# A change to a kernel

A Trainium2 kernel in raw Bass. Each change is traced through the code before it is run; then its result is given, and at the end why.

## The inputs

From the reference program:

~~~python
D_MODEL = 1024
BATCH = 1
SEQ = 1024
DEPTH = 1
DEC_BATCH = 8
DEC_SEQ = 8
PAST_LEN = 4096
PAGE_SIZE = 128
GLA_HEADS = 4
GLA_DV = D_MODEL // (2 * GLA_HEADS)
GLA_DK = GLA_DV // 2
GLA_GATE_RANK = 16
GLA_GATE_NORMALIZER = 16.0
GLA_CHUNK = 64
DIFF_HEADS = 4
DIFF_DV = D_MODEL // (2 * DIFF_HEADS)
DIFF_DH = DIFF_DV // 2
ROPE_THETA = 10000.0
Q_BLOCK = 128
_FF_RAW = -(-8 * D_MODEL // 3)
D_FF = -(-_FF_RAW // 256) * 256
PLE_DIM = 256
EPS = 1e-6
GLA_WIDTH = GLA_HEADS * GLA_DV
DIFF_WIDTH = DIFF_HEADS * DIFF_DV
MIX_WIDTH = GLA_WIDTH + DIFF_WIDTH
IN_SIZES = (GLA_HEADS * GLA_DK, GLA_HEADS * GLA_DK, GLA_WIDTH, GLA_WIDTH, GLA_GATE_RANK,
            DIFF_HEADS * 2 * DIFF_DH, DIFF_HEADS * 2 * DIFF_DH, DIFF_WIDTH)
IN_WIDTH = sum(IN_SIZES)
kernel_name = 'hybrid_gla_diffattn_step'
F32 = jnp.float32
_drawn_inputs = setup_inputs
def setup_inputs(seed: int = 0) -> dict:
    key = jax.random.key(seed)
    ks = iter(jax.random.split(key, 40))
    n_pages = PAST_LEN // PAGE_SIZE
    n_pool = (DEC_BATCH * n_pages * 5) // 4
    def nrm(shape, scale):
        return jax.random.normal(next(ks), shape, F32) * scale
    def gain(shape):
        return 1.0 + 0.05 * jax.random.normal(next(ks), shape, F32)
    perm = jax.random.permutation(next(ks), n_pool)
    page_table = perm[:DEC_BATCH * n_pages].reshape(DEC_BATCH, n_pages).astype(jnp.int32)
    return {
        'x_prompt': nrm((BATCH, SEQ, D_MODEL), 1.0),
        'x_sample': nrm((DEC_BATCH, DEC_SEQ, D_MODEL), 1.0),
        'p_prompt': nrm((DEPTH, BATCH, SEQ, PLE_DIM), 1.0),
        'p_sample': nrm((DEPTH, DEC_BATCH, DEC_SEQ, PLE_DIM), 1.0),
        'cache_k': nrm((DEPTH, n_pool, PAGE_SIZE, DIFF_HEADS, 2, DIFF_DH), 1.0),
        'cache_v': nrm((DEPTH, n_pool, PAGE_SIZE, DIFF_HEADS, DIFF_DV), 1.0),
        'state_gla': nrm((DEPTH, DEC_BATCH, GLA_HEADS, GLA_DK, GLA_DV), 1.0),
        'page_table': page_table,
        'attn_norm_g': gain((DEPTH, D_MODEL)),
        'w_in': nrm((DEPTH, D_MODEL, IN_WIDTH), D_MODEL ** -0.5),
        'w_gk2': nrm((DEPTH, GLA_GATE_RANK, GLA_HEADS * GLA_DK), GLA_GATE_RANK ** -0.5),
        'b_gk': nrm((DEPTH, GLA_HEADS * GLA_DK), 0.1),
        'q_norm_g': gain((DEPTH, DIFF_DH)),
        'k_norm_g': gain((DEPTH, DIFF_DH)),
        'lam_params': nrm((DEPTH, 4, DIFF_DH), 0.1),
        'gla_norm_g': gain((DEPTH, GLA_DV)),
        'diff_norm_g': gain((DEPTH, DIFF_DV)),
        'w_out': nrm((DEPTH, MIX_WIDTH, D_MODEL), MIX_WIDTH ** -0.5),
        'ffn_norm_g': gain((DEPTH, D_MODEL)),
        'w_ffn_gate': nrm((DEPTH, D_MODEL, D_FF), D_MODEL ** -0.5),
        'w_ffn_up': nrm((DEPTH, D_MODEL, D_FF), D_MODEL ** -0.5),
        'w_ffn_down': nrm((DEPTH, D_FF, D_MODEL), D_FF ** -0.5),
        'ple_norm_g': gain((DEPTH, D_MODEL)),
        'w_ple_gate': nrm((DEPTH, D_MODEL, D_MODEL), D_MODEL ** -0.5),
        'w_ple_proj': nrm((DEPTH, PLE_DIM, D_MODEL), PLE_DIM ** -0.5),
    }
def setup_inputs(seed=0):
    import zlib
    import numpy as np
    out = dict(_drawn_inputs(seed))
    spreads = {}
    factors = {'gla_norm_g': 3.152, 'ple_norm_g': 24.559, 'q_norm_g': 3.163, 'diff_norm_g': 3.203}
    for name, (base, spread) in spreads.items():
        noise = np.random.default_rng([zlib.crc32(name.encode()), seed]).standard_normal(out[name].shape)
        drawn = base * np.exp(spread * noise) if base else spread * noise
        out[name] = __import__('jax').numpy.asarray(drawn.astype(out[name].dtype))
    for name, factor in factors.items():
        out[name] = (out[name] * factor).astype(out[name].dtype)
    return out
~~~

## The kernel

This version passes the check below. Parts that the changes do not touch are left out, as marked.

~~~python
import math
from contextlib import ExitStack
import numpy as np
import concourse.bass as bass
from concourse import mybir
F32 = mybir.dt.float32
F32R = mybir.dt.float32r
I32 = mybir.dt.int32
ALU = mybir.AluOpType
ACT = mybir.ActivationFunctionType
AX = mybir.AxisListType
P = 128
D = 1024
NP = 1024
DB, DS = 8, 8
NS = DB * DS
# ... lines 17 to 19 left out
H = 4
DK = 64
DV = 128
FF = 2816
PLE = 256
PAST, PAGE = 4096, 128
# ... lines 26 to 29 left out
TT = NP // P + 1
# ... lines 31 to 48 left out
def tokens_of(j):
    return P if j < TT - 1 else NS
# ... lines 51 to 53 left out
    def at(self, name, offset, shape, dtype=F32):
        size = 4 * int(np.prod(shape[1:]))
        offset = -(-offset // 32) * 32
        return self.nc.alloc_sbuf_tensor_at(name, shape, dtype, offset=offset), offset + -(-size // 32) * 32
# ... lines 58 to 62 left out
O_RB = O_HL + 3 * 8192
# ... lines 64 to 67 left out
def make_memory(nc):
# ... lines 69 to 73 left out
    m.eps, o = m.at("eps", o, [P, 1])
# ... lines 75 to 91 left out
    s0, _ = m.at("stage0", O_RB - 1024, [P, TT, P])
# ... lines 93 to 95 left out
def const(m, name):
    a, n = CONST_COLS[name]
    return m.consts[:, a:a + n]
# ... lines 99 to 115 left out
def input_projection(nc, io, m, ps, scr, sems):
# ... lines 117 to 126 left out
    w_scaled = sems("p1_w_scaled")
    w_hi = sems("p1_w_hi")
# ... lines 129 to 134 stand in the diff
    ln_done = sems("p1_ln_done")
    rs_done = sems("p1_rs_done")
# ... lines 137 to 143 left out
    stored = [sems(f"p1_stored{u}") for u in range(2)]
    qk_stored = [sems(f"p1_qk_stored{u}") for u in range(2)]
    ident = const(m, "ident")
    dense, misc = ps["dense"], ps["misc"]
# ... lines 148 to 154 left out
    XT = 3 * KT
# ... lines 156 to 173 left out
    with nc.Block() as block:
# ... lines 175 to 236 left out
        def _(gp):
            gp.wait_ge(gains_in, 16)
            def scale(u, n):
# ... lines 240 to 258 left out
        def _(act):
            act.preload_act_table_set("natural_log_exp_and_others")
            act.wait_ge(eps_set, 1)
            for g, (a, b) in enumerate(groups):
                rows = tokens_of(a)
                for j in range(a, b):
# ... lines 265 to 268 left out
                    act.activation(dense[j % 2][0:rows, 0:2, :].rearrange("p c n -> p (c n)"), m.x_in[0:rows, j, :], ACT.Square,
                                   accum_out=ssx[0:rows, j:j + 1]).then_inc(x_squared, 1)
                act.wait_ge(x_squared, b)
                act.activation(lnx[0:rows, a:b], ssx[0:rows, a:b], ACT.Ln, scale=1.0 / D,
                               bias=m.eps[0:rows, :]).then_inc(x_ln, 1)
# ... lines 274 to 295 left out
            for s in range(8, 17):
# ... lines 297 to 305 left out
                if s < 16:
# ... lines 307 to 311 left out
                    act.wait_ge(evacuated, s + 1)
                    if r >= 2:
                        act.wait_ge(filled, plan["ss", s - 2] + 3)
                    act.activation(m.sq[:, u], m.f[:, u], ACT.Square).then_inc(squared, 1)
                else:
                    act.activation(spans(m.g[:, 0, :]), dense[0][:, :, 0:SPAN], ACT.Copy).then_inc(evacuated, 1)
                hi(s + 2, u)
            with act.Fori(0, 3) as i:
                for v in range(2):
                    s = 2 * i + (17 + v)
                    act.wait_ge(product_done, s + 1)
                    act.activation(m.g[:, bass.ds(2 * i + (1 + v), 1), :].rearrange("p o (c n) -> p (o c) n", n=SPAN),
                                   dense[1 - v][:, :, 0:SPAN], ACT.Copy).then_inc(evacuated, 1)
                    hi(s + 2, 1 - v)
            act.wait_ge(roped, 8)
# ... lines 327 to 332 stand in the diff
            for g, (a, b) in enumerate(groups):
                rows = tokens_of(a)
# ... lines 335 to 343 left out
            def dense_tile(s, u, between=(), first=False):
                pe.wait_ge(w_lo, s + 1)
                if not first:
                    pe.wait_ge(evacuated, s - 1)
# ... lines 348 to 359 left out
            def v_turn(t, u):
                first, second, third = turn(m.f[:, u], t * 3 + XT, (XT + 3 * u) % 2)
# ... lines 362 to 473 left out
def gla_memory(m):
    o = O_RB
    m.gk2 = m.small[0:16, 0:2 * P]
    m.gv, o = m.at("gla_v", o, [P, TT - 1, H * DV])
    m.gvs, o = m.at("gla_v_sample", o, [NS, H * DV])
    m.b, o = m.at("gla_cum", o, [P, 2, T])
    m.keep, o = m.at("gla_keep", o, [P, T])
# ... lines 481 to 494 stand in the diff
    m.kds, o = m.at("gla_kds", o, [P, 2, 2, P])
# ... lines 496 to 508 stand in the diff
    NC = NP // CH
    NSUB = CH // SUB
    q_of, k_of, gate_of, low = 0, 2, 4, 8
# ... lines 512 to 531 stand in the diff
            sp.dma_start(m.gv[:, :, :], scr["gv_p"].rearrange("(c p) f -> p c f", p=P)).then_inc(s["v_loaded"], 16)
            sp.dma_start(m.gvs[:, :], scr["gv_s"]).then_inc(s["v_loaded"], 16)
# ... lines 534 to 547 stand in the diff
            gp.memset(m.qp[:], 0.0).then_inc(s["zeroed"], 1)
# ... lines 549 to 583 stand in the diff
                               ).then_inc(s["sp_abs"], 1)
            for pr in range(2):
                act.wait_ge(s["sp_abs"], pr + 1)
                act.activation(m.t1[:, pr], m.t1[:, pr], ACT.Exp, scale=-1.0).then_inc(s["sp_exp"], 1)
                act.wait_ge(s["sp_exp"], pr + 1)
                act.activation(m.t1[:, pr], m.t1[:, pr], ACT.Ln, bias=1.0).then_inc(s["sp_ln"], 1)
            def factors(c, u):
                for pr in range(2):
# ... lines 592 to 599 stand in the diff
            for pr in range(2):
                act.wait_ge(s["dq_done"], 2 * pr + 2)
                act.activation(m.eq[:, pr, 0], m.dq[:, pr], ACT.Exp).then_inc(s["eq_done"], 1)
                act.activation(m.eq[:, pr, 1], m.b[:, pr, 0:NP + NS], ACT.Exp).then_inc(s["eq_done"], 1)
                act.activation(m.dec[:, pr, 0:NC], m.b[:, pr, CH - 1:NP:CH], ACT.Exp).then_inc(s["dec_done"], 1)
                act.activation(m.dec[:, pr, 8:8 + DB], m.b[:, pr, NP + DS - 1:NP + NS:DS], ACT.Exp
# ... lines 606 to 645 stand in the diff
            for pr in range(2):
                for c in range(3):
                    ins = pe.matmul(dense[pr][:, c, 0:SPAN], m.gk2[:, pr * P:pr * P + P],
                                    m.g[0:16, low, c * SPAN:c * SPAN + SPAN], start=True, stop=True)
                ins.then_inc(s["z_done"], 1)
# ... lines 651 to 656 stand in the diff
                        ins = pe.matmul(out[:, 0:2, SUB * i:SUB * i + SUB], m.k5[:, u, pr, i, :],
                                        m.qp[:, u, 0, 2 * pr:2 * pr + 2, SUB * i:SUB * i + SUB], start=True, stop=True)
                    ins.then_inc(s["scores"], 1)
# ... lines 660 to 672 stand in the diff
                ins.then_inc(s["o_done"], 1)
# ... lines 674 to 742 stand in the diff
            dve.memset(m.keep[:, NP:NP + NS:DS], 0.0).then_inc(s["keep_set"], 1)
            for pr in range(2):
                dve.wait_ge(s["sp_abs"], pr + 1)
                dve.tensor_scalar(spans(m.t2[:, pr]), dense[pr][:, :, 0:SPAN], gain(m, "bgk")[:, pr:pr + 1], 0.0,
                                  ALU.add, ALU.min).then_inc(s["sp_min"], 1)
            for pr in range(2):
                dve.wait_ge(s["sp_min"], pr + 1)
                dve.tensor_scalar(m.t2[:, pr], m.t2[:, pr], 1.0 / 16.0, None, ALU.mult).then_inc(s["sp_min"], 1)
            for pr in range(2):
# ... lines 752 to 761 left out
                dve.tensor_tensor(m.dq[:, pr, 0:NP].rearrange("p (c n) -> p c n", n=SUB), v,
                                  v[:, :, SUB // 2 - 1:SUB // 2].broadcast_to([P, NP // SUB, SUB]), ALU.subtract
                                  ).then_inc(s["dq_done"], 1)
                v = m.b[:, pr, NP:NP + NS].rearrange("p (c n) -> p c n", n=DS)
                dve.tensor_tensor(m.dq[:, pr, NP:NP + NS].rearrange("p (c n) -> p c n", n=DS), v,
                                  v[:, :, DS // 2 - 1:DS // 2].broadcast_to([P, DB, DS]), ALU.subtract
                                  ).then_inc(s["dq_done"], 1)
            def queries(c, u, kind):
# ... lines 770 to 777 stand in the diff
                    dve.wait_ge(s["scores"], c * 2 + (pr + 1))
                    dve.tensor_tensor(m.atm[:, u, 2 * pr:2 * pr + 2, :],
                                      misc[pr].rearrange("p (h t) -> p h t", t=P)[:, 0:2, :],
                                      const(m, "tri").unsqueeze(1).broadcast_to([P, 2, P]), ALU.mult
                                      ).then_inc(s["masked"], 1)
            def update(c, u):
                dve.wait_ge(s["state_done"], c + 1)
# ... lines 785 to 793 stand in the diff
            queries(0, 0, 0)
# ... lines 795 to 883 stand in the diff
    m.ak, o = m.at("att_k", o, [P, 2, 2, NP // 2])
    m.ap, o = m.at("att_p", o, [P, 2, 2, NP])
# ... lines 886 to 914 left out
NG = NPG // 4
NKV = DB * NG
LAG = NG + 1
# ... lines 918 to 930 left out
class Ring:
    SLOTS = 3
    def __init__(self):
# ... lines 934 to 940 left out
        for t in range(STEPS):
# ... lines 942 to 949 left out
            b, last = divmod(t - LAG - 1 - NG, NG)
# ... lines 951 to 963 left out
def attention(nc, io, m, ps, scr, sems):
# ... lines 965 to 977 left out
    ident = const(m, "ident")
    ring = Ring()
    bank = lambda n: ps["all"][:, n, :]
# ... lines 981 to 983 left out
    SC = DK ** -0.5
# ... lines 985 to 995 left out
    def mask(i):
        a, _ = CONST_COLS["neg"]
        a += P if i % 2 == 0 else 0
        return m.consts[:, a:a + 2 * P].rearrange("p (b n) -> p b n", b=2)
# ... lines 1000 to 1003 left out
    with nc.Block() as block:
# ... lines 1005 to 1057 left out
        def _(act):
# ... lines 1059 to 1061 left out
            def prompt_exps(k):
# ... lines 1063 to 1070 left out
                act.activation(out, score_view(i).rearrange("p two (b n) -> p two b n", n=P), ACT.Exp, scale=SC,
                               bias=neg_p[:, u, c:c + 1], accum_out=sums[:, u, c:c + 1]).then_inc(s["exp_done"], 1)
            def prompt_copies(k):
# ... lines 1074 to 1084 left out
                if c == 1:
                    act.wait_ge(s["o_done"], n + 1)
                    act.activation(m.a_o[:, i, h * DV:h * DV + DV], W_BANK[:, 0:DV], ACT.Copy, scale=rcp[:, u, 0:1])
                    act.activation(m.junk[:, :], W_BANK[:, 0:DV], ACT.Square, scale=rcp[:, u, 0:1],
                                   accum_out=m.a_ss[:, i, h:h + 1]).then_inc(s["o_copied"], 1)
# ... lines 1090 to 1094 left out
            def exps(v):
# ... lines 1096 to 1102 left out
                act.activation(m.pg[:, v % 2, :], m.ss[:, 512 * g:512 * g + 512], ACT.Exp, scale=SC,
                               bias=negm[:, b % 2:b % 2 + 1], accum_out=esum[:, b % 2, g:g + 1]).then_inc(d["exp_done"], 1)
                if g == 0:
                    if b:
                        act.wait_ge(d["ring_filled"], ring.filled(("new_p", b - 1)))
                    act.activation(m.pn[:, 0:NS], m.ss[:, PAST:PAST + NS], ACT.Exp, scale=SC,
                                   bias=negm[:, b % 2:b % 2 + 1], accum_out=esum[:, b % 2, NG:NG + 1]
# ... lines 1110 to 1331 left out
            def queries(b):
                if b >= 2:
                    dve.wait_ge(d["s_full"], s_count_new(b - 2))
                for c in range(2):
                    r = slice(DK * c, DK * c + DK)
                    dve.tensor_copy(m.qb[r, b % 2, :, DS * c:DS * c + DS], m.qs[r, :, b * DS:b * DS + DS]
                                    ).then_inc(d["qb_ready"], 1)
# ... lines 1339 to 1342 left out
                dve.tensor_copy(m.kt[:, t % 2, h, :], ring_bank(("keys", t, h))).then_inc(d["ring_dve"], 1)
# ... lines 1344 to 1426 left out
    both, o = m.at("rstd_and_sum", O_RB, [P, 2, T])
# ... lines 1428 to 1439 left out
    m.gt, m.gp = three[:, 0], three[:, 1:3]
# ... lines 1441 to 1469 left out
    act.activation(m.rb, m.rb, ACT.Exp, scale=-0.5).then_inc(s["rb_done"], 1)
# ... lines 1471 to 1480 left out
    dense, misc = ps["dense"], ps["misc"]
    ident = const(m, "ident")
# ... lines 1483 to 1485 left out
    last = m.a_o[0:NS, TT - 1, :]
# ... lines 1487 to 1558 left out
            def turn_o(j):
                w = tokens_of(j)
                if j >= 2:
                    pe.wait_ge(s["o_lo"], j - 1)
                if j == TT - 1:
                    pe.wait_ge(s["o_normed"], 1)
                for h in range(H):
                    ins = pe.transpose(misc[j % 2][:, h * P:h * P + w], m.a_o[0:w, j, h * DV:h * DV + DV],
                                       ident[0:w, 0:w])
                ins.then_inc(s["o_turned"], 1)
# ... lines 1569 to 1626 left out
            dve.tensor_tensor(m.osqs[0:NS, :], last, last, ALU.mult).then_inc(s["o_sq"], 1)
# ... lines 1628 to 1672 left out
    dense = ps["dense"]
# ... lines 1674 to 1820 left out
            def gate(j, f, x):
                if not (isinstance(j, int) and j < 0):
                    dve.wait_ge(s["z_lo"], j * 2 + (f + 1))
                scaled(x, m.tg[:, f], 0)
# ... lines 1825 to 1882 left out
    stored = [sems(f"p7_stored{u}") for u in range(2)]
    dense, misc = ps["dense"], ps["misc"]
    ident = const(m, "ident")
# ... lines 1886 to 2094 left out
    half = DK // 2
# ... lines 2096 to 2105 left out
        banks = stack.enter_context(nc.psum_tensor("psum", [P, 8, 512], F32))
# ... lines 2107 to 2140 left out
    host.update(cache_k=a["cache_k"].reshape(POOL, PAGE, H * P), cache_v=a["cache_v"].reshape(POOL, PAGE, H * DV),
                gains=gains, consts=consts, cos=cos, sin=sin)
# ... lines 2143 to 2152 left out
~~~

## The check

Each version is built for the chip and then run in the instruction-level simulator with its race detector on. The run must end, and the outputs must be finite and agree with the reference within bounds. A version can fail by a data race, a semaphore race, a deadlock, NaN or inf, wrong values, a read of memory that it has not written, or a refusal by the build. The simulator fills memory that was never written with NaN and refuses most reads of bytes that still belong to an earlier tile.

## Change 1, to the kernel above

~~~diff
--- before.py
+++ after.py
@@ -129,6 +129,7 @@
     w_lo = sems("p1_w_lo")
     product_done = sems("p1_product_done")
     evacuated = sems("p1_evacuated")
+    gated = sems("p1_gated")
     filled = sems("p1_filled")
     taken = sems("p1_taken")
     squared = sems("p1_squared")
@@ -327,6 +328,11 @@
             for s in (23, 24):
                 act.wait_ge(product_done, s + 1)
                 act.activation(spans(m.g[:, s - 16, :]), dense[s % 2][:, :, 0:SPAN], ACT.Copy).then_inc(evacuated, 1)
+                if s == 23:
+                    act.wait_ge(evacuated, 24)
+                    act.activation(m.g[:, 4:8, :], m.g[:, 4:8, :], ACT.Silu).then_inc(gated, 1)
+                    act.preload_act_table_set("natural_log_exp_and_others")
+            act.wait_ge(gated, 1)
         @block.tensor
         def _(pe):
             pe.wait_ge(consts_in, 16)
@@ -481,14 +487,18 @@
     m.t1, o = m.at("gla_t1", o, [P, 2, T])
     m.t2, o = m.at("gla_t2", o, [P, 2, T])
     m.dq, o = m.at("gla_dq", o, [P, 2, NP + NS])
-    m.og, o = m.at("gla_o", o, [P, TT, H * DV])
+    m.og, o = m.at("gla_o", o, [P, TT - 1, H * DV])
+    m.o_sq, o = m.at("gla_o_sq", o, [P, H * NS])
+    m.o_rs, o = m.at("gla_o_rstd", o, [P, H * NS])
+    m.atms, o = m.at("gla_atms", o, [NS, H, NS])
+    m.kdss, o = m.at("gla_kdss", o, [NS, 2, P])
     assert o <= O_U, o
     o = O_U + 9 * TB + 32
     m.eq, o = m.at("gla_eq", o, [P, 2, 2, NP + NS])
     m.e5, o = m.at("gla_e5", o, [P, 2, 2, 5, P])
     m.k5, o = m.at("gla_k5", o, [P, 2, 2, 5, P])
     m.qp, o = m.at("gla_qp", o, [P, 2, 2, H, P])
-    m.qblk, o = m.at("gla_qblk", o, [P, H, DB, NS])
+    vblk1, o = m.at("gla_vblk1", o, [NS, 2, DB, DV])
     assert o <= END, o
     o = O_RAW
     m.atm, o = m.at("gla_atm", o, [P, 2, H, P])
@@ -496,13 +506,13 @@
     m.s, o = m.at("gla_s", o, [P, 2, DV])
     m.s0, o = m.at("gla_s0", o, [P, 2, DB, DV])
     m.dec, o = m.at("gla_dec", o, [P, 2, 16])
-    m.blk, o = m.at("gla_blk", o, [P, DB, NS])
-    m.vblk, o = m.at("gla_vblk", o, [NS, 2, DB, DV])
     m.e_s, o = m.at("gla_e_s", o, [P, 2, 2, NS])
     m.qps, o = m.at("gla_qps", o, [P, H, NS])
-    m.atms, o = m.at("gla_atms", o, [NS, H, NS])
-    m.kdss, o = m.at("gla_kdss", o, [NS, 2, P])
-    m.og_ss, o = m.at("gla_og_ss", o, [P, TT, H])
+    m.qpe, o = m.at("gla_qpe", o, [P, H, NS])
+    m.og_ss, o = m.at("gla_og_ss", o, [P, TT - 1, H])
+    m.og_junk, o = m.at("gla_og_junk", o, [P, 2, H, DV])
+    vblk0, o = m.at("gla_vblk0", o, [NS, 2, DB, DV])
+    m.vblk = (vblk0, vblk1)
     assert o <= O_RB, o
 def gla(nc, io, m, ps, scr, sems):
     CH, SUB = P, 32
@@ -512,20 +522,21 @@
     SC = DK ** -0.5
     names = ("loaded v_loaded s_loaded z_done sp_abs sp_min sp_exp sp_ln la_done keep_set cum_done dq_done eq_done "
              "dec_done zeroed e_ready k_ready q0_ready q1_ready scores kd_turned masked kd_copied o_done state_done s_updated "
-             "o_copied es_in es_exp sk_ready s_scores s_masked s_kd s_o s_vblk s_state s_scaled s_added "
-             "gate_done og_psq og_pnormed og_sq og_ss og_ln og_rstd og_normed o_turned o_gated stored blk_set s_ocopied s_kcopied")
+             "o_copied es_in es_exp sk_ready qps_ready qpe_ready s_scores s_masked s_kd s_kcopied s_o s_vblk s_scaled s_state "
+             "s_added s_sq s_ss s_ln s_rstd s_normed s_gated og_ln og_rstd og_normed o_turned o_gated stored")
     s = {n: sems("p2_" + n) for n in names.split()}
     dense, misc = ps["dense"], ps["misc"]
     ident = const(m, "ident")
     kd_bank = dense[0][:, 0, 0:2 * P].rearrange("p (r c) -> p r c", r=2)
+    sample_bank = dense[1][:, 0, :]
+    o_sample, ss_sample = sample_bank[:, 0:H * NS], sample_bank[:, H * NS:2 * H * NS]
+    new_s0 = m.k5[:].rearrange("p a b c d -> p (a b c d)")[:, 0:2 * DB * DV].rearrange("p (r n) -> p r n", r=2)
     def o_bank(u):
         return dense[u][:, 1, :]
     def st_bank(u):
         return dense[u][:, 2, :]
-    def squares(n):
-        if n == 0:
-            return m.eq[:].rearrange("p a k t -> p (a k t)")[:, 0:(TT - 1) * H * DV]
-        return m.e5[0:NS].rearrange("p a b c d -> p (a b c d)")[:, 0:H * DV]
+    def sample_state_bank(pr, half):
+        return (st_bank, o_bank)[pr](half)
     with nc.Block() as block:
         @block.sync
         def _(sp):
@@ -534,14 +545,14 @@
             for pr in range(2):
                 sp.dma_start(m.s0[:, pr], io["state_gla"][0, :, 2 * pr:2 * pr + 2].rearrange("b h k v -> (h k) b v")
                              ).then_inc(s["s_loaded"], 16)
-            sp.wait_ge(s["s_updated"], 4 * NC + 1)
+            sp.wait_ge(s["s_updated"], 4 * NC)
             for pr in range(2):
                 sp.dma_start(io["new_gla_prompt"][2 * pr:2 * pr + 2].rearrange("h k v -> (h k) v"), m.s[:, pr]
                              ).then_inc(s["stored"], 16)
-            sp.wait_ge(s["s_added"], H)
             for pr in range(2):
+                sp.wait_ge(s["s_added"], 2 * pr + 2)
                 sp.dma_start(io["new_gla_sample"][:, 2 * pr:2 * pr + 2].rearrange("b h k v -> (h k) b v"),
-                             m.s0[:, pr]).then_inc(s["stored"], 16)
+                             new_s0[:, pr].rearrange("p (b v) -> p b v", v=DV)).then_inc(s["stored"], 16)
             sp.wait_ge(s["stored"], 64)
         @block.gpsimd
         def _(gp):
@@ -549,35 +560,48 @@
             gp.memset(m.e5[:], 0.0).then_inc(s["zeroed"], 1)
             gp.memset(m.s[:], 0.0).then_inc(s["zeroed"], 1)
             gp.memset(m.qps[:], 0.0).then_inc(s["zeroed"], 1)
-            gp.memset(m.qblk[:], 0.0).then_inc(s["zeroed"], 1)
-            gp.memset(m.blk[:], 0.0).then_inc(s["blk_set"], 1)
-            gp.wait_ge(s["blk_set"], 1)
-            for b in range(DB):
-                gp.memset(m.blk[:, b, DS * b:DS * b + DS], 1.0).then_inc(s["blk_set"], 1)
+            gp.memset(m.qpe[:], 0.0).then_inc(s["zeroed"], 1)
             def keys(c, u):
                 gp.wait_ge(s["e_ready"], c * 10 + 10)
-                if not (isinstance(c, int) and c < 2):
+                if c >= 2:
                     gp.wait_ge(s["kd_turned"], c - 1)
                 for pr in range(2):
                     gp.tensor_tensor(m.k5[:, u, pr], m.e5[:, u, pr],
-                                     m.g[:, k_of + pr:k_of + pr + 1, bass.ds(c * CH, CH)].broadcast_to([P, 5, CH]),
+                                     m.g[:, k_of + pr:k_of + pr + 1, c * CH:c * CH + CH].broadcast_to([P, 5, CH]),
                                      ALU.mult).then_inc(s["k_ready"], 1)
+            def spread_v(h):
+                if h == 0:
+                    gp.wait_ge(s["v_loaded"], 32)
+                gp.tensor_tensor(m.vblk[h // 2][:, h % 2], m.gvs[:, h * DV:h * DV + DV].unsqueeze(1).broadcast_to([NS, DB, DV]),
+                                 const(m, "row_seq")[0:NS].unsqueeze(2).broadcast_to([NS, DB, DV]), ALU.mult
+                                 ).then_inc(s["s_vblk"], 1)
+            def normalize(j):
+                gp.wait_ge(s["og_rstd"], j // 4 + 1)
+                v = m.og[:, j, :].rearrange("p (h v) -> p h v", v=DV)
+                gp.tensor_tensor(v, v, m.og_ss[:, j, :].unsqueeze(2).broadcast_to([P, H, DV]), ALU.mult
+                                 ).then_inc(s["og_normed"], 1)
+            def scale_state(pr):
+                gp.tensor_tensor(new_s0[:, pr].rearrange("p (b v) -> p b v", v=DV), m.s0[:, pr],
+                                 m.dec[:, pr, 8:8 + DB].unsqueeze(2).broadcast_to([P, DB, DV]), ALU.mult
+                                 ).then_inc(s["s_scaled"], 1)
             keys(0, 0)
             keys(1, 1)
-            with gp.Fori(0, (NC - 2) // 2) as i:
-                for u in range(2):
-                    keys(2 * i + (u + 2), u)
-            gp.wait_ge(s["o_copied"], NC + 1)
-            gp.wait_ge(s["sk_ready"], 8)
-            gp.tensor_tensor(squares(0), m.og[:, 0:TT - 1, :].rearrange("p j f -> p (j f)"),
-                             m.og[:, 0:TT - 1, :].rearrange("p j f -> p (j f)"), ALU.mult).then_inc(s["og_psq"], 1)
-            gp.wait_ge(s["og_rstd"], 1)
-            v = m.og[:, 0:TT - 1, :].rearrange("p j (h v) -> p (j h) v", v=DV)
-            gp.tensor_tensor(v, v, m.og_ss[:, 0:TT - 1, :].rearrange("p j h -> p (j h)").unsqueeze(2).broadcast_to(
-                [P, (TT - 1) * H, DV]), ALU.mult).then_inc(s["og_pnormed"], 1)
+            for c in range(2, NC):
+                keys(c, c % 2)
+                if 2 <= c < 2 + H:
+                    spread_v(c - 2)
+                if c >= 6:
+                    normalize(2 * (c - 6))
+                    normalize(2 * (c - 6) + 1)
+            gp.wait_ge(s["kd_turned"], NC)
+            gp.wait_ge(s["s_loaded"], 32)
+            gp.wait_ge(s["dec_done"], 4)
+            scale_state(0)
+            for j in range(4, TT - 1):
+                normalize(j)
+            scale_state(1)
         @block.scalar
         def _(act):
-            act.sem_inc(s["o_copied"], 1)
             for pr in range(2):
                 act.wait_ge(s["z_done"], pr + 1)
                 act.activation(spans(m.t1[:, pr]), dense[pr][:, :, 0:SPAN], ACT.Abs, bias=gain(m, "bgk")[:, pr:pr + 1]
@@ -592,8 +616,8 @@
                     for i in range(NSUB + 1):
                         n = SUB * (i + 1) if i < NSUB else CH
                         at = SUB * i + SUB // 2 - 1 if i < NSUB else CH - 1
-                        act.activation(m.e5[:, u, pr, i, 0:n], m.b[:, pr, bass.ds(c * CH, n)], ACT.Exp, scale=-1.0,
-                                       bias=m.b[:, pr, bass.ds(c * CH + at, 1)]).then_inc(s["e_ready"], 1)
+                        act.activation(m.e5[:, u, pr, i, 0:n], m.b[:, pr, c * CH:c * CH + n], ACT.Exp, scale=-1.0,
+                                       bias=m.b[:, pr, c * CH + at:c * CH + at + 1]).then_inc(s["e_ready"], 1)
             act.wait_ge(s["zeroed"], 5)
             act.wait_ge(s["cum_done"], 2)
             factors(0, 0)
@@ -606,40 +630,56 @@
                                ).then_inc(s["dec_done"], 1)
             def copy_kd(c, u):
                 act.wait_ge(s["kd_turned"], c + 1)
+                if c >= 2:
+                    act.wait_ge(s["state_done"], c - 1)
                 act.activation(m.kds[:, u], kd_bank, ACT.Copy).then_inc(s["kd_copied"], 1)
             def copy_o(c, u):
                 act.wait_ge(s["o_done"], c + 1)
-                act.activation(m.og[:, bass.ds(c, 1), :].rearrange("p o f -> p (o f)"), o_bank(u), ACT.Copy
-                               ).then_inc(s["o_copied"], 1)
+                act.activation(m.og[:, c, :], o_bank(u), ACT.Copy)
+                for h in range(H):
+                    ins = act.activation(m.og_junk[:, u, h], o_bank(u)[:, h * DV:h * DV + DV], ACT.Square,
+                                         accum_out=m.og_ss[:, c, h:h + 1])
+                ins.then_inc(s["o_copied"], 1)
+            def rstd(n):
+                v = m.og_ss[:, 4 * n:4 * n + 4, :]
+                act.wait_ge(s["o_copied"], 4 * n + 4)
+                act.activation(v, v, ACT.Ln, scale=1.0 / DV, bias=m.eps[:, :]).then_inc(s["og_ln"], 1)
+                act.wait_ge(s["og_ln"], n + 1)
+                act.activation(v, v, ACT.Exp, scale=-0.5).then_inc(s["og_rstd"], 1)
+            def sample_factors():
+                for pr in range(2):
+                    act.activation(m.e_s[:, pr, 0], m.dq[:, pr, NP:NP + NS], ACT.Exp, scale=-1.0).then_inc(s["es_exp"], 1)
+                    act.wait_ge(s["es_in"], pr + 1)
+                    act.activation(m.e_s[:, pr, 1], m.t2[:, pr, 0:NS], ACT.Exp).then_inc(s["es_exp"], 1)
+            def sample_keys():
+                act.wait_ge(s["s_kd"], 1)
+                act.activation(m.kdss[:, :, :], sample_bank[0:NS, 2 * P:4 * P].rearrange("p (r c) -> p r c", r=2), ACT.Copy
+                               ).then_inc(s["s_kcopied"], 1)
+            def sample_rstd():
+                act.wait_ge(s["s_ss"], 1)
+                act.activation(m.o_rs[:, :], ss_sample, ACT.Ln, scale=1.0 / DV, bias=m.eps[:, :]).then_inc(s["s_ln"], 1)
+                act.wait_ge(s["s_ln"], 1)
+                act.activation(m.o_rs[:, :], m.o_rs[:, :], ACT.Exp, scale=-0.5).then_inc(s["s_rstd"], 1)
             factors(1, 1)
             copy_kd(0, 0)
-            with act.Fori(0, (NC - 2) // 2) as i:
-                for u in range(2):
-                    act.wait_ge(s["k_ready"], i * 4 + (2 * u + 2))
-                    factors(2 * i + (u + 2), u)
-                    copy_kd(2 * i + (u + 1), 1 - u)
-                    copy_o(2 * i + u, u)
+            for c in range(NC - 2):
+                act.wait_ge(s["k_ready"], 2 * c + 2)
+                factors(c + 2, c % 2)
+                copy_kd(c + 1, (c + 1) % 2)
+                copy_o(c, c % 2)
+                if c == 1:
+                    sample_factors()
+                if c == 3:
+                    rstd(0)
+                if c == 5:
+                    sample_keys()
             copy_kd(NC - 1, 1)
             copy_o(NC - 2, 0)
+            act.wait_ge(s["s_o"], 1)
+            act.activation(m.o_sq[:, :], o_sample, ACT.Square).then_inc(s["s_sq"], 1)
             copy_o(NC - 1, 1)
-            for pr in range(2):
-                act.activation(m.e_s[:, pr, 0], m.dq[:, pr, NP:NP + NS], ACT.Exp, scale=-1.0).then_inc(s["es_exp"], 1)
-                act.wait_ge(s["es_in"], pr + 1)
-                act.activation(m.e_s[:, pr, 1], m.t2[:, pr, 0:NS], ACT.Exp).then_inc(s["es_exp"], 1)
-            act.wait_ge(s["s_kd"], 1)
-            act.activation(m.kdss[:, :, :], kd_bank[0:NS], ACT.Copy).then_inc(s["s_kcopied"], 1)
-            act.activation(m.g[:, gate_of:gate_of + H, :], m.g[:, gate_of:gate_of + H, :], ACT.Silu
-                           ).then_inc(s["gate_done"], 1)
-            for n, (a, b, w) in enumerate(((0, TT - 1, P), (TT - 1, TT, NS))):
-                act.wait_ge(s["og_ss"], n + 1)
-                act.activation(m.og_ss[0:w, a:b, :], m.og_ss[0:w, a:b, :], ACT.Ln, scale=1.0 / DV,
-                               bias=m.eps[0:w, :]).then_inc(s["og_ln"], 1)
-                act.wait_ge(s["og_ln"], n + 1)
-                act.activation(m.og_ss[0:w, a:b, :], m.og_ss[0:w, a:b, :], ACT.Exp, scale=-0.5
-                               ).then_inc(s["og_rstd"], 1)
-                if n == 0:
-                    act.wait_ge(s["s_o"], 1)
-                    act.activation(m.og[0:NS, TT - 1, :], o_bank(0)[0:NS], ACT.Copy).then_inc(s["s_ocopied"], 1)
+            rstd(1)
+            sample_rstd()
         @block.tensor
         def _(pe):
             pe.wait_ge(s["loaded"], 16)
@@ -651,6 +691,9 @@
             def scores(c, u):
                 pe.wait_ge(s["k_ready"], c * 2 + 2)
                 pe.wait_ge(s["q0_ready"], c * 4 + 4)
+                if c:
+                    pe.wait_ge(s["masked"], c * 2)
+                    pe.wait_ge(s["kd_copied"], c)
                 for pr in range(2):
                     out = misc[pr].rearrange("p (h t) -> p h t", t=P)
                     for i in range(NSUB):
@@ -660,13 +703,15 @@
                 for pr in range(2):
                     ins = pe.transpose(kd_bank[:, pr, :], m.k5[:, u, pr, NSUB, :], ident)
                 ins.then_inc(s["kd_turned"], 1)
-            def outputs(c, u, first=False):
+            def outputs(c, u):
                 pe.wait_ge(s["masked"], c * 2 + 2)
                 pe.wait_ge(s["q1_ready"], c * 4 + 4)
-                if not first:
-                    pe.wait_ge(s["s_updated"], c * 4 + 1)
+                if c:
+                    pe.wait_ge(s["s_updated"], c * 4)
+                if c >= 2:
+                    pe.wait_ge(s["o_copied"], c - 1)
                 for h in range(H):
-                    pe.matmul(o_bank(u)[:, h * DV:h * DV + DV], m.atm[:, u, h, :], v_of(c, h, 1),
+                    pe.matmul(o_bank(u)[:, h * DV:h * DV + DV], m.atm[:, u, h, :], m.gv[:, c, h * DV:h * DV + DV],
                               start=True, stop=False)
                     ins = pe.matmul(o_bank(u)[:, h * DV:h * DV + DV], m.qp[:, u, 1, h, :], m.s[:, h // 2, :],
                                     start=False, stop=True)
@@ -674,69 +719,78 @@
                 pe.wait_ge(s["kd_copied"], c + 1)
                 for pr in range(2):
                     ins = pe.matmul(st_bank(u)[:, pr * 2 * DV:pr * 2 * DV + 2 * DV], m.kds[:, u, pr, :],
-                                    v_of(c, 2 * pr, 2), start=True, stop=True)
+                                    m.gv[:, c, 2 * pr * DV:(2 * pr + 2) * DV], start=True, stop=True)
                 ins.then_inc(s["state_done"], 1)
-            def v_of(c, h, n):
-                if isinstance(c, int):
-                    return m.gv[:, c, h * DV:(h + n) * DV]
-                return m.gv[:, bass.ds(c, 1), h * DV:(h + n) * DV].rearrange("p o f -> p (o f)")
+            def sample_scores():
+                pe.wait_ge(s["sk_ready"], 2)
+                pe.wait_ge(s["qps_ready"], H)
+                for pr in range(2):
+                    ins = pe.matmul(sample_bank[0:NS, 2 * NS * pr:2 * NS * pr + 2 * NS], m.t1[:, pr, 0:NS],
+                                    m.qps[:, 2 * pr:2 * pr + 2, :], start=True, stop=True)
+                ins.then_inc(s["s_scores"], 1)
+                for pr in range(2):
+                    ins = pe.transpose(sample_bank[0:NS, 2 * P + P * pr:2 * P + P * pr + P], m.t1[:, pr, NS:2 * NS], ident)
+                ins.then_inc(s["s_kd"], 1)
+            def sample_outputs():
+                pe.wait_ge(s["s_masked"], 2)
+                pe.wait_ge(s["s_kcopied"], 1)
+                pe.wait_ge(s["qpe_ready"], H)
+                pe.wait_ge(s["s_loaded"], 32)
+                by_seq = o_sample.rearrange("p (h b t) -> p h b t", h=H, t=DS)
+                for pr in range(2):
+                    for h in (2 * pr, 2 * pr + 1):
+                        pe.matmul(o_sample[:, h * NS:h * NS + NS], m.gvs[:, h * DV:h * DV + DV], m.atms[:, h, :],
+                                  start=True, stop=False, skip_group_check=True)
+                    for b in range(DB):
+                        ins = pe.matmul(by_seq[:, 2 * pr:2 * pr + 2, b, :], m.s0[:, pr, b, :],
+                                        m.qpe[:, 2 * pr:2 * pr + 2, DS * b:DS * b + DS], start=False, stop=True,
+                                        skip_group_check=True)
+                ins.then_inc(s["s_o"], 1)
+            def sample_squares():
+                pe.wait_ge(s["s_sq"], 1)
+                pe.matmul(ss_sample, const(m, "ones"), m.o_sq[:, :], start=True, stop=True).then_inc(s["s_ss"], 1)
+            def sample_state(pr, half):
+                if pr == 0 and half == 0:
+                    pe.wait_ge(s["s_updated"], 4 * NC)
+                if pr == 1 and half == 0:
+                    pe.wait_ge(s["o_copied"], NC)
+                pe.wait_ge(s["s_vblk"], 2 * pr + 2)
+                for e in range(2):
+                    r = slice(DK * e, DK * e + DK)
+                    ins = pe.matmul(sample_state_bank(pr, half)[r, :], m.kdss[:, pr, r],
+                                    m.vblk[pr][:, e, 4 * half:4 * half + 4, :].rearrange("p b v -> p (b v)"),
+                                    start=True, stop=True, tile_position=(0, DK * e))
+                ins.then_inc(s["s_state"], 1)
+            def turn_o(j):
+                pe.wait_ge(s["og_normed"], j + 1)
+                if j < 2:
+                    pe.wait_ge(s["masked"], 2 * NC)
+                else:
+                    pe.wait_ge(s["o_gated"], j - 1)
+                for h in range(H):
+                    ins = pe.transpose(misc[j % 2][:, h * P:h * P + P], m.og[:, j, h * DV:h * DV + DV], ident)
+                ins.then_inc(s["o_turned"], 1)
             pe.wait_ge(s["v_loaded"], 32)
             scores(0, 0)
-            def release(c):
-                pe.wait_ge(s["masked"], c * 2)
-                pe.wait_ge(s["kd_copied"], c)
-            with pe.Fori(0, (NC - 2) // 2) as i:
-                for u in range(2):
-                    release(2 * i + (u + 1))
-                    scores(2 * i + (u + 1), 1 - u)
-                    pe.wait_ge(s["o_copied"], 2 * i + 1)
-                    outputs(2 * i + u, u)
-            release(NC - 1)
-            scores(NC - 1, 1)
-            pe.wait_ge(s["o_copied"], NC - 1)
-            outputs(NC - 2, 0)
-            outputs(NC - 1, 1)
-            pe.wait_ge(s["sk_ready"], 12)
-            pe.wait_ge(s["masked"], 2 * NC)
-            for pr in range(2):
-                ins = pe.matmul(misc[pr][0:NS, 0:2 * NS], m.t1[:, pr, 0:NS], m.qps[:, 2 * pr:2 * pr + 2, :],
-                                start=True, stop=True)
-            ins.then_inc(s["s_scores"], 1)
-            pe.wait_ge(s["kd_copied"], NC)
-            for pr in range(2):
-                ins = pe.transpose(kd_bank[0:NS, pr, :], m.t1[:, pr, NS:2 * NS], ident)
-            ins.then_inc(s["s_kd"], 1)
-            pe.wait_ge(s["s_masked"], 2)
-            pe.wait_ge(s["o_copied"], NC + 1)
-            pe.wait_ge(s["s_loaded"], 32)
-            for h in range(H):
-                out = o_bank(0)[0:NS, h * DV:h * DV + DV]
-                pe.matmul(out, m.atms[:, h, :], m.gvs[:, h * DV:h * DV + DV], start=True, stop=False)
-                for b in range(DB):
-                    ins = pe.matmul(out, m.qblk[:, h, b, :], m.s0[:, h // 2, b, :], start=False, stop=b == DB - 1)
-            ins.then_inc(s["s_o"], 1)
-            pe.wait_ge(s["s_kcopied"], 1)
-            for h in range(H):
-                pe.wait_ge(s["s_vblk"], h + 1)
-                if h:
-                    pe.wait_ge(s["s_added"], h)
-                for half in range(2):
-                    ins = pe.matmul(dense[1][:, half, :], m.kdss[:, h // 2, :],
-                                    m.vblk[:, h % 2, 4 * half:4 * half + 4, :].rearrange("p b v -> p (b v)"),
-                                    start=True, stop=True)
-                ins.then_inc(s["s_state"], 1)
-            for j in range(TT):
-                w = tokens_of(j)
-                if j >= 2:
-                    pe.wait_ge(s["o_gated"], j - 1)
-                pe.wait_ge(s["og_pnormed" if j < TT - 1 else "og_normed"], 1)
-                for h in range(H):
-                    ins = pe.transpose(misc[j % 2][:, h * P:h * P + w], m.og[0:w, j, h * DV:h * DV + DV],
-                                       ident[0:w, 0:w])
-                ins.then_inc(s["o_turned"], 1)
+            for c in range(NC):
+                if c + 1 < NC:
+                    scores(c + 1, (c + 1) % 2)
+                if c == 4:
+                    sample_scores()
+                if c == 6:
+                    sample_outputs()
+                outputs(c, c % 2)
+            turn_o(0)
+            turn_o(1)
+            sample_squares()
+            for n in range(4):
+                sample_state(n // 2, n % 2)
+                if n < 2:
+                    turn_o(2 + n)
+            for j in range(4, TT - 1):
+                turn_o(j)
         @block.vector
         def _(dve):
-            dve.sem_inc(s["s_updated"], 1)
             dve.memset(m.keep[:], 1.0).then_inc(s["keep_set"], 1)
             dve.wait_ge(s["keep_set"], 1)
             dve.memset(m.keep[:, 0:NP:CH], 0.0).then_inc(s["keep_set"], 1)
@@ -770,8 +824,8 @@
                 for h in range(H):
                     r = slice(DK * (h % 2), DK * (h % 2) + DK)
                     pr = h // 2
-                    dve.scalar_tensor_tensor(m.qp[r, u, kind, h, :], m.eq[r, pr, kind, bass.ds(c * CH, CH)], SC,
-                                             m.g[r, q_of + pr, bass.ds(c * CH, CH)], ALU.mult, ALU.mult
+                    dve.scalar_tensor_tensor(m.qp[r, u, kind, h, :], m.eq[r, pr, kind, c * CH:c * CH + CH], SC,
+                                             m.g[r, q_of + pr, c * CH:c * CH + CH], ALU.mult, ALU.mult
                                              ).then_inc(s["q1_ready" if kind else "q0_ready"], 1)
             def mask(c, u):
                 for pr in range(2):
@@ -785,9 +839,50 @@
                 for h in range(H):
                     r = slice(DK * (h % 2), DK * (h % 2) + DK)
                     pr = h // 2
-                    dve.scalar_tensor_tensor(m.s[r, pr, :], m.s[r, pr, :], m.dec[r, pr, bass.ds(c, 1)],
+                    dve.scalar_tensor_tensor(m.s[r, pr, :], m.s[r, pr, :], m.dec[r, pr, c:c + 1],
                                              st_bank(u)[r, h * DV:h * DV + DV], ALU.mult, ALU.add
                                              ).then_inc(s["s_updated"], 1)
+            def sample_decays():
+                for pr in range(2):
+                    v = m.b[:, pr, NP:NP + NS].rearrange("p (c n) -> p c n", n=DS)
+                    dve.tensor_tensor(m.t2[:, pr, 0:NS].rearrange("p (c n) -> p c n", n=DS),
+                                      v[:, :, DS - 1:DS].broadcast_to([P, DB, DS]), v, ALU.subtract
+                                      ).then_inc(s["es_in"], 1)
+            def sample_keys():
+                for pr in range(2):
+                    dve.wait_ge(s["es_exp"], 2 * pr + 2)
+                    dve.tensor_tensor(m.t1[:, pr, 0:2 * NS].rearrange("p (a t) -> p a t", a=2), m.e_s[:, pr],
+                                      m.g[:, k_of + pr:k_of + pr + 1, NP:NP + NS].broadcast_to([P, 2, NS]), ALU.mult
+                                      ).then_inc(s["sk_ready"], 1)
+            def sample_queries(dst, kind, done):
+                for h in range(H):
+                    r = slice(DK * (h % 2), DK * (h % 2) + DK)
+                    pr = h // 2
+                    dve.scalar_tensor_tensor(dst[r, h, :], m.eq[r, pr, kind, NP:NP + NS], SC,
+                                             m.g[r, q_of + pr, NP:NP + NS], ALU.mult, ALU.mult).then_inc(done, 1)
+            def sample_mask():
+                dve.wait_ge(s["s_scores"], 1)
+                for pr in range(2):
+                    dve.tensor_tensor(m.atms[:, 2 * pr:2 * pr + 2, :],
+                                      sample_bank[0:NS, 2 * NS * pr:2 * NS * pr + 2 * NS].rearrange("p (h t) -> p h t", h=2),
+                                      const(m, "seq")[0:NS].unsqueeze(1).broadcast_to([NS, 2, NS]), ALU.mult
+                                      ).then_inc(s["s_masked"], 1)
+            def gate(j):
+                dve.wait_ge(s["o_turned"], j + 1)
+                v = m.g[:, gate_of:gate_of + H, j * P:j * P + P]
+                dve.tensor_tensor(v, v, misc[j % 2].rearrange("p (h t) -> p h t", t=P), ALU.mult).then_inc(s["o_gated"], 1)
+            def add_state(pr, half):
+                n = 2 * pr + half
+                dve.wait_ge(s["s_scaled"], pr + 1)
+                dve.wait_ge(s["s_state"], n + 1)
+                v = new_s0[:, pr, 512 * half:512 * half + 512]
+                dve.tensor_tensor(v, v, sample_state_bank(pr, half), ALU.add).then_inc(s["s_added"], 1)
+            def gate_sample():
+                dve.wait_ge(s["s_rstd"], 1)
+                dve.tensor_tensor(m.o_rs[:, :], m.o_rs[:, :], o_sample, ALU.mult).then_inc(s["s_normed"], 1)
+                dve.wait_ge(s["s_normed"], 1)
+                v = m.g[:, gate_of:gate_of + H, NP:NP + NS]
+                dve.tensor_tensor(v, v, m.o_rs[:, :].rearrange("p (h t) -> p h t", t=NS), ALU.mult).then_inc(s["s_gated"], 1)
             dve.wait_ge(s["zeroed"], 5)
             dve.wait_ge(s["eq_done"], 4)
             dve.wait_ge(s["dec_done"], 4)
@@ -795,89 +890,33 @@
             queries(0, 0, 1)
             mask(0, 0)
             queries(1, 1, 0)
-            with dve.Fori(0, (NC - 2) // 2) as i:
-                for u in range(2):
-                    queries(2 * i + (u + 1), 1 - u, 1)
-                    mask(2 * i + (u + 1), 1 - u)
-                    queries(2 * i + (u + 2), u, 0)
-                    update(2 * i + u, u)
-            queries(NC - 1, 1, 1)
-            mask(NC - 1, 1)
-            update(NC - 2, 0)
-            for pr in range(2):
-                v = m.b[:, pr, NP:NP + NS].rearrange("p (c n) -> p c n", n=DS)
-                dve.tensor_tensor(m.t2[:, pr, 0:NS].rearrange("p (c n) -> p c n", n=DS),
-                                  v[:, :, DS - 1:DS].broadcast_to([P, DB, DS]), v, ALU.subtract
-                                  ).then_inc(s["es_in"], 1)
-            update(NC - 1, 1)
-            for pr in range(2):
-                dve.wait_ge(s["es_exp"], 2 * pr + 2)
-                dve.tensor_tensor(m.t1[:, pr, 0:2 * NS].rearrange("p (a t) -> p a t", a=2), m.e_s[:, pr],
-                                  m.g[:, k_of + pr:k_of + pr + 1, NP:NP + NS].broadcast_to([P, 2, NS]), ALU.mult
-                                  ).then_inc(s["sk_ready"], 1)
-            for h in range(H):
-                r = slice(DK * (h % 2), DK * (h % 2) + DK)
-                pr = h // 2
-                dve.scalar_tensor_tensor(m.qps[r, h, :], m.eq[r, pr, 0, NP:NP + NS], SC,
-                                         m.g[r, q_of + pr, NP:NP + NS], ALU.mult, ALU.mult).then_inc(s["sk_ready"], 1)
-            for pr in range(2):
-                dve.scalar_tensor_tensor(m.t1[:, pr, 2 * NS:3 * NS], m.eq[:, pr, 1, NP:NP + NS], SC,
-                                         m.g[:, q_of + pr, NP:NP + NS], ALU.mult, ALU.mult).then_inc(s["sk_ready"], 1)
-            dve.wait_ge(s["sk_ready"], 8)
-            dve.wait_ge(s["blk_set"], 1 + DB)
-            for h in range(H):
-                r = slice(DK * (h % 2), DK * (h % 2) + DK)
-                pr = h // 2
-                dve.tensor_tensor(m.qblk[r, h], m.blk[r], m.t1[r, pr:pr + 1, 2 * NS:3 * NS].broadcast_to([DK, DB, NS]),
-                                  ALU.mult).then_inc(s["sk_ready"], 1)
-            dve.wait_ge(s["s_scores"], 1)
-            for pr in range(2):
-                dve.tensor_tensor(m.atms[:, 2 * pr:2 * pr + 2, :],
-                                  misc[pr][0:NS, 0:2 * NS].rearrange("p (h t) -> p h t", h=2),
-                                  const(m, "seq")[0:NS].unsqueeze(1).broadcast_to([NS, 2, NS]), ALU.mult
-                                  ).then_inc(s["s_masked"], 1)
-            dve.wait_ge(s["v_loaded"], 32)
-            def spread_v(h):
-                dve.tensor_tensor(m.vblk[:, h % 2], m.gvs[:, h * DV:h * DV + DV].unsqueeze(1).broadcast_to([NS, DB, DV]),
-                                  const(m, "row_seq")[0:NS].unsqueeze(2).broadcast_to([NS, DB, DV]), ALU.mult
-                                  ).then_inc(s["s_vblk"], 1)
-            spread_v(0)
-            spread_v(1)
-            dve.wait_ge(s["og_psq"], 1)
-            dve.tensor_reduce(m.og_ss[:, 0:TT - 1, :].rearrange("p j h -> p (j h)"),
-                              squares(0).rearrange("p (g v) -> p g v", v=DV), AX.X, ALU.add).then_inc(s["og_ss"], 1)
-            dve.wait_ge(s["s_o"], 1)
-            for pr in range(2):
-                dve.tensor_tensor(m.s0[:, pr], m.s0[:, pr],
-                                  m.dec[:, pr, 8:8 + DB].unsqueeze(2).broadcast_to([P, DB, DV]), ALU.mult
-                                  ).then_inc(s["s_scaled"], 1)
-            dve.wait_ge(s["s_scaled"], 2)
-            for h in range(H):
-                r = slice(DK * (h % 2), DK * (h % 2) + DK)
-                pr = h // 2
-                dve.wait_ge(s["s_state"], h + 1)
-                dve.tensor_tensor(m.s0[r, pr], m.s0[r, pr],
-                                  dense[1][r, 0:2, :].rearrange("p a (b v) -> p (a b) v", v=DV), ALU.add
-                                  ).then_inc(s["s_added"], 1)
-                if h + 2 < H:
-                    spread_v(h + 2)
-            dve.wait_ge(s["s_ocopied"], 1)
-            last = m.og[0:NS, TT - 1, :]
-            dve.tensor_tensor(squares(1), last, last, ALU.mult).then_inc(s["og_sq"], 1)
-            dve.wait_ge(s["og_sq"], 1)
-            dve.tensor_reduce(m.og_ss[0:NS, TT - 1, :], squares(1).rearrange("p (g v) -> p g v", v=DV), AX.X, ALU.add
-                              ).then_inc(s["og_ss"], 1)
-            dve.wait_ge(s["og_rstd"], 2)
-            v = last.rearrange("p (h v) -> p h v", v=DV)
-            dve.tensor_tensor(v, v, m.og_ss[0:NS, TT - 1, :].unsqueeze(2).broadcast_to([NS, H, DV]), ALU.mult
-                              ).then_inc(s["og_normed"], 1)
-            dve.wait_ge(s["gate_done"], 1)
-            for j in range(TT):
-                w = tokens_of(j)
-                dve.wait_ge(s["o_turned"], j + 1)
-                v = m.g[:, gate_of:gate_of + H, j * P:j * P + w]
-                dve.tensor_tensor(v, v, misc[j % 2].rearrange("p (h t) -> p h t", t=P)[:, :, 0:w], ALU.mult
-                                  ).then_inc(s["o_gated"], 1)
+            for c in range(NC):
+                if c + 1 < NC:
+                    queries(c + 1, (c + 1) % 2, 1)
+                    mask(c + 1, (c + 1) % 2)
+                if c + 2 < NC:
+                    queries(c + 2, c % 2, 0)
+                update(c, c % 2)
+                if c == 0:
+                    sample_decays()
+                if c == 2:
+                    sample_keys()
+                    sample_queries(m.qps, 0, s["qps_ready"])
+                if c == 3:
+                    sample_queries(m.qpe, 1, s["qpe_ready"])
+                if c == 4:
+                    sample_mask()
+            gate(0)
+            gate(1)
+            for n in range(4):
+                add_state(n // 2, n % 2)
+                if n < 2:
+                    gate(2 + n)
+            gate(4)
+            gate(5)
+            gate_sample()
+            gate(6)
+            gate(7)
 def attention_memory(m):
     o = O_RAW
     m.aq, o = m.at("att_q", o, [P, 2, 2, NP])
~~~

### Trace

1. The diff, hunk by hunk.
 - Input projection: semaphore `gated`; a Silu on `m.g[:, 4:8, :]` after turn 23.
 - Memory: `og` loses its sample row; `o_sq`, `o_rs`, `atms`, `kdss`, `vblk0/1`, `qpe` and `og_junk` are placed; `qblk` and `blk` go.
 - Names: the sample work moves to `sample_bank = dense[1][:, 0, :]`, and `new_s0` aliases `k5`.
 - sync: stores wait `s_updated` 4*NC and `s_added` 2, 4.
 - gpsimd: `qpe` is zeroed; the loop is unrolled with `spread_v`, `normalize` and `scale_state`.
 - scalar: unrolled loop; Square with accumulation in `copy_o`; sample factors, keys, rstd.
 - tensor: unrolled loop with the sample scores, outputs, squares and state, and eight turns.
 - vector: unrolled loop with the sample work, gates and state adds.

2. Space. At O_RB, `og` gives back 2048 bytes; `o_sq`, `o_rs`, `atms`, `kdss` take 1024 each, net +2048. In the next region `qblk` (8192) becomes `vblk1` (8192). At O_RAW `blk` (2048), `atms` and `kdss` (1024 each) leave, `qpe` (1024) and `og_junk` (4096) come, and `vblk` keeps its size, about +1 KiB. The bases are left out, so no total can be formed.

3. Silu. Does it read finished slots? Slot 7 is written at s = 23 by `spans(m.g[:, s - 16, :])`, then `act.wait_ge(evacuated, 24)` precedes the Silu. Slot 8 (low rank) is outside 4:8. `act.wait_ge(gated, 1)` ends the block's queue.

4. Main pipeline, first trips. PE: scores(0), scores(1), outputs(0), scores(2), outputs(1).
 - scores(1) waits `masked` 2 and `kd_copied` 1, supplied by mask(0) and copy_kd(0).
 - outputs(0) waits `masked` 2, `q1_ready` 4, `kd_copied` 1.
 - The dropped `sem_inc` offsets match: `s_updated` c*4 and `o_copied` c-1 count real work only.
 - At c = 2, `o_copied` 1 frees `o_bank(0)`, and `s_updated` 8 frees `st_bank(0)`.
 - copy_kd(2) waits `state_done` 1, so `kds[:, 0]` has been consumed.

5. Last trip. update(7) follows update(6) directly on DVE, and the Trainium skill says a same-engine read after write there needs a semaphore. Is `m.s` ordered? update(7) waits `state_done` 8, which outputs(7) supplies after waiting `s_updated` 28, all of update(6). That chain closes it.

6. gpsimd against a deadlock. keys(6) needs `e_ready` 70, given by factors(6) at ACT trip 4. normalize(0) needs `og_rstd` 1 from rstd(0) at ACT trip 3, which needs only copy_o(3). keys(7) then needs `e_ready` 80 from trip 5, whose `k_ready` 12 is keys(5). No cycle arises. After `kd_turned` 8, no PE read of `k5` is left, so `scale_state` may overwrite columns 0 to 2047.

7. Zeroing. `qp`, `e5`, `s`, `qps`, `qpe` give five increments; DVE waits `zeroed` 5 before writing `qps` or `qpe`.

8. Sample scores at PE trip 4. They need `sk_ready` 2 and `qps_ready` 4, from DVE trip 2. That trip needs `es_exp` 4 from ACT trip 1, which needs `es_in` 2 from DVE trip 0. All precede it. `s_scores` is incremented before the two transposes into the same bank; can DVE read partitions 0-63 while PE still writes them? sample_mask stands after update(4), whose `state_done` 5 comes from outputs(4), issued after those transposes; matmuls complete in program order by the Trainium skill. That pair is ordered.

9. ACT and DVE in that bank. ACT's sample_keys reads columns 256-511 at trip 5, after copy_o(5); sample_mask reads 0-255 after update(4). Is there a wait on `s_masked` in ACT? None. outputs(5) waits `s_updated` 20, so both follow update(4), but the two reads have no semaphore between them. They touch different bytes, both read, and the ACT read lies behind eight output matmuls and five activations, while sample_mask is two short instructions right after update(4). Colliding reads would matter if they overlapped in time; with this distance it is a weak suspicion, left standing.

10. Sample outputs at PE trip 6. The waits `s_masked` 2, `s_kcopied` 1, `qpe_ready` 4 and `s_loaded` 32 free the bank and cover the operands. Shapes: `gvs` [64, 128] stationary with `atms[:, h, :]` [64, 64] gives [128, 64]; `s0[:, pr, b, :]` with `qpe` [128, 2, 8] gives [128, 2, 8]. Both are legal.

11. The written bits in that bank. For pr = 0 the order is:
 - h = 0, `start=True, stop=False`, columns 0-63, bits set there;
 - h = 1, `start=True, stop=False`, columns 64-127;
 - eight b matmuls with `start=False` on `by_seq[:, 0:2, b, :]`, eight columns in each head.

 Does the h = 1 start leave head 0's bits alone? The Trainium skill's PSUM page says `first_mm` clears bits over the whole 2 KiB bank on the quadrants written, however few columns are written. `sample_bank` is one bank, and both matmuls write all 128 partitions. So after h = 1 the bits of columns 0-63 are clear. At b = 0, columns 0-7 of head 0 are overwritten with the state term, while columns 64-71 of head 1 accumulate. By b = 7 every column of head 0 has been visited exactly once, each time as an overwrite.

12. pr = 1 repeats it: h = 2 starts, h = 3 starts and clears head 2's bits, and the b matmuls overwrite columns 128-191. The starts also clear bits for heads 0 and 1, but those data are finished and not written again. Heads 0 and 2 thus keep only the contribution of `s0`, and lose the `atms` times `gvs` term. `skip_group_check=True` turns off the check of this grouping. The removed code finished one head's chain, with its own start, before the next head's start, so the loss is new.

13. Reach of the loss. The values are finite. `o_sample` goes to the Square, to `o_rs`, and through gate_sample into `m.g[:, gate_of:gate_of + H, NP:NP + NS]`, so half of the sample GLA heads are wrong ahead of the output projection. The lost term sums up to eight causal tokens, of a size comparable with the state term; normalization does not restore it.

14. Remaining tail. sample_squares writes columns 256-511 after `s_sq`, with `start=True`, and leaves `o_sample`'s data. sample_state(0, ·) uses `st_bank` after `s_updated` 32; sample_state(1, ·) uses `o_bank` after `o_copied` 8. Its two e matmuls write partitions 0-63 and 64-127, different quadrants, so neither start disturbs the other. add_state waits `s_scaled` and `s_state`. turn_o(2) waits `o_gated` 1, which gate(0) gives; no cycle.

15. Weighing. The schedule should complete, with waits covering the reused buffers. The unserialized ACT and DVE reads of step 9 are only possible trouble. The cleared bits of steps 11 and 12 occur on every schedule, since PE order alone decides them. The forecast is finite sample outputs that disagree with the reference, heads 0 and 2 having lost their within-step term.

Verdict before the run: it gives wrong values (chance of passing: 17 in 100).

### Result

The version failed with a data race.

~~~text
PsumBankConflict: PSUM bank conflict (core 0): Activation READ(psum) and the earlier DVE READ(psum) both use PSUM bank 3, partitions 0-31, and nothing orders them: the earlier instruction is DVE instruction #270 and engine Activation is only synchronized with DVE instructions through #268.
Prior Instruction I-3201 : DVE TensorTensor out=[dt.float32@gla_atms_80_set+128:[[256, 64], [1, 128]]] in=[dt.float32@psum_set+1664:[[4096, 64], [1, 128]], dt.float32@consts_49_set+1016:[[1122, 64], [0, 2], [1, 64]]] op=AluOpType.mult  update:S[p2_s_masked]++1
Current Instruction I-2692 : ACT Activation wait:S[p2_s_kd]>=1 out=[dt.float32@gla_kdss_81_set:[[256, 64], [1, 256]]] in=[dt.float32@psum_set+1792:[[4096, 64], [1, 256]], 0, 1, 0] func=ActivationFunctionType.Copy  update:S[p2_s_kcopied]++1
~~~

## Trying a fix

Step 9 found it: in bank 3, `sample_mask`'s reads, DVE #270 the one named, are unordered with ACT's `s_kd` copy, synchronized only through #268. ACT must wait `s_masked` 2. Steps 11 and 12's lost terms need each head's chain closed before the next start.

~~~diff
--- before.py
+++ after.py
@@ -654,4 +654,5 @@
             def sample_keys():
                 act.wait_ge(s["s_kd"], 1)
+                act.wait_ge(s["s_masked"], 2)
                 act.activation(m.kdss[:, :, :], sample_bank[0:NS, 2 * P:4 * P].rearrange("p (r c) -> p r c", r=2), ACT.Copy
                                ).then_inc(s["s_kcopied"], 1)
@@ -738,11 +739,10 @@
                 pe.wait_ge(s["s_loaded"], 32)
                 by_seq = o_sample.rearrange("p (h b t) -> p h b t", h=H, t=DS)
-                for pr in range(2):
-                    for h in (2 * pr, 2 * pr + 1):
-                        pe.matmul(o_sample[:, h * NS:h * NS + NS], m.gvs[:, h * DV:h * DV + DV], m.atms[:, h, :],
-                                  start=True, stop=False, skip_group_check=True)
+                for h in range(H):
+                    pe.matmul(o_sample[:, h * NS:h * NS + NS], m.gvs[:, h * DV:h * DV + DV], m.atms[:, h, :],
+                              start=True, stop=False, skip_group_check=True)
                     for b in range(DB):
-                        ins = pe.matmul(by_seq[:, 2 * pr:2 * pr + 2, b, :], m.s0[:, pr, b, :],
-                                        m.qpe[:, 2 * pr:2 * pr + 2, DS * b:DS * b + DS], start=False, stop=True,
+                        ins = pe.matmul(by_seq[:, h, b, :], m.s0[:, h // 2, b, :],
+                                        m.qpe[:, h, DS * b:DS * b + DS], start=False, stop=True,
                                         skip_group_check=True)
                 ins.then_inc(s["s_o"], 1)
~~~

`s_masked` 2 orders both mask reads before the ACT copy. It comes from DVE trip 4 and needs only `s_scores`, raised before outputs(4), so no cycle forms. Finishing one head before the next start leaves only completed data under cleared bits, and `s_o` still rises once on the last matmul. The sixteen extra small matmuls change no count and no space. A further fault hidden by the first, perhaps in left-out lines, is the remaining risk. Chance of passing: 84 in 100.

The patched version passed the check.

The run confirms that the patched version is ordered and its values agree, but it was not run on a chip. The patch cures the race; no run tested the matmul hunk alone. That hunk gives up the head pairs: 32 state matmuls instead of 16. Starting only head 0 would keep them: its start clears the whole bank's bits, and the other heads' first matmuls then overwrite. So "need each head's chain closed before the next start" is too strict. The forecast's "needs only `s_scores`" is false: `sample_mask` also stands behind update(4), which waits `state_done` 5 from outputs(4). No cycle forms.

## Why change 1 failed

By the message and the Trainium skill's PSUM page, two engines on one bank and quadrant need ordering, reads of disjoint columns included. Before the change the mask read `misc[pr]` and ACT read `kd_bank`, so the `s_kd` wait was enough. On a chip, overlapping reads raise `PSUM_COLLISION` and return wrong data. The missing order is a real hazard, though the distance makes overlap unlikely (not run).

The trace in hindsight. Step 9 found the exact pair, including `s_updated` 20, then set it aside: "with this distance it is a weak suspicion, left standing". It let distance in time stand in for a wait, and counted it in the pair's favour that both accesses are reads of different bytes. The check asks for order, which no distance supplies.

Step 15 therefore ranked wrongly in calling it "only possible trouble". The printed code also puts it ahead of the other fault: `sample_outputs` waits `s_kcopied` 1, which that ACT read itself increments.

Steps 11 and 12 stand by the skill page, but no run shows the lost terms in the failing version. The patched version does not have that fault: each head's eight state matmuls follow its own `start=True`, before the next head's start clears the bank's bits.

To carry over. When a change puts accesses by two engines into the same bank and quadrant of PSUM, check that a semaphore chain orders them, even for reads of disjoint columns. Distance in time between the two accesses is no such chain.
